# A change to a kernel

A Trainium2 kernel in Tile for eight cores. Each change is traced through the code before it is run; then its result is given, and at the end why.

## The inputs

From the reference program:

~~~python
D_MODEL = 1024
BATCH = 1
SEQ = 2048
DEPTH = 2
N_MIXERS = 2
N_GLA = (DEPTH + 1) // N_MIXERS
N_RWKV = DEPTH // N_MIXERS
GLA_HEADS = 4
GLA_KEY_WIDTH = D_MODEL // 2
GLA_VAL_WIDTH = D_MODEL
GLA_DK = GLA_KEY_WIDTH // GLA_HEADS
GLA_DV = GLA_VAL_WIDTH // GLA_HEADS
GLA_GATE_RANK = 16
GLA_GATE_NORMALIZER = 16.0
GLA_CHUNK = 64
GLA_IN = 2 * GLA_KEY_WIDTH + 2 * GLA_VAL_WIDTH + GLA_GATE_RANK
RWKV_HEAD = 64
RWKV_WIDTH = D_MODEL
RWKV_HEADS = RWKV_WIDTH // RWKV_HEAD
RWKV_DECAY_RANK = 64
RWKV_ICLR_RANK = 64
RWKV_IN = 4 * RWKV_WIDTH + RWKV_DECAY_RANK + RWKV_ICLR_RANK
RMS_EPS = 1e-6
GN_EPS = 64e-5
kernel_name = "hybrid_gla_rwkv7_interleaved"
_first_inputs = setup_float32
_narrow_inputs = setup_float32
~~~

The reference program's inputs, by name, type and shape, before any split over the cores:

~~~text
x: bfloat16 [1, 2048, 1024]
gla_pre_norm: bfloat16 [1, 1024]
gla_w_in: bfloat16 [1, 1024, 3088]
gla_w_alpha_up: bfloat16 [1, 16, 512]
gla_b_alpha: bfloat16 [1, 512]
gla_head_norm: bfloat16 [1, 256]
gla_w_out: bfloat16 [1, 1024, 1024]
gla_post_norm: bfloat16 [1, 1024]
rwkv_pre_norm: bfloat16 [1, 1024]
rwkv_w_in: bfloat16 [1, 1024, 4224]
rwkv_mu: bfloat16 [1, 4224]
rwkv_w0: bfloat16 [1, 1024]
rwkv_w_decay_up: bfloat16 [1, 64, 1024]
rwkv_a0: bfloat16 [1, 1024]
rwkv_w_iclr_up: bfloat16 [1, 64, 1024]
rwkv_k_k: bfloat16 [1, 1024]
rwkv_k_a: bfloat16 [1, 1024]
rwkv_r_k: bfloat16 [1, 16, 64]
rwkv_ln_w: bfloat16 [1, 1024]
rwkv_ln_b: bfloat16 [1, 1024]
rwkv_w_out: bfloat16 [1, 1024, 1024]
rwkv_post_norm: bfloat16 [1, 1024]
~~~

## The kernel

This version passes the check below. Parts that the changes do not touch are left out, as marked.

~~~python
from concourse import mybir
import concourse.bass as bass
from contextlib import nullcontext
from itertools import chain
ACT = mybir.ActivationFunctionType
ALU = mybir.AluOpType
BF = mybir.dt.bfloat16
F32 = mybir.dt.float32
U8 = mybir.dt.uint8
RG8 = [list(range(8))]
SHARD = ("core_a", "core_b", "hbm")
NRING = 9
EM05 = 0.6065306597126334
LN256 = 5.545177444479562
def input_shard_spec():
    return {"x": (None, SHARD, None)}
def kernel(tc, ins, outs):
    nc = tc.nc
    V, S, G, T = nc.vector, nc.scalar, nc.gpsimd, nc.tensor
    pid = nc.partition_id()
    with (
        tc.sbuf_pool(name="cst", bufs=1) as cst,
        tc.sbuf_pool(name="wk", bufs=2) as wk,
        tc.sbuf_pool(name="ring", bufs=NRING) as ring,
        tc.psum_pool(name="pw", bufs=8) as pwk,
    ):
        def ct(name, shape, dt=BF):
            return cst.tile(shape, dt, name=name)
        def pa(dt=F32):
            return pwk.tile([128, 512], F32, name="pwf", tag="pw")
        def pw(dt=F32):
            if dt is BF:
                return pwk.tile([128, 1024], BF, name="pwb", tag="pw")
            return pwk.tile([128, 512], F32, name="pwf", tag="pw")
        def act_set(nm):
            return tc.keep_in_program_order(S.preload_act_table_set(nm))
        gpcm = tc.sbuf_pool(name="gla", bufs=1, reuse_waits="tile")
        gp = gpcm.__enter__()
        xs = gp.tile([128, 2, 1024], BF, name="xs")
        gwd = ins["gla_w_in"][0].rearrange("(k p) c -> p k c", p=128)
        rwd = ins["rwkv_w_in"][0].rearrange("(k p) c -> p k c", p=128)
        gwo_d = ins["gla_w_out"][0].rearrange("(k p) c -> p k c", p=128)
        rwo_d = ins["rwkv_w_out"][0].rearrange("(k p) c -> p k c", p=128)
        order = [("g", gwd, c) for c in (512, 1024, 1536, 0, 2048, 2560)] + [("go", gwo_d, c) for c in (0, 512)]
        order += [("r", rwd, c) for c in (1024, 1536, 0, 2048, 3072, 512, 2560, 3584)] + [("ro", rwo_d, c) for c in (0, 512)]
        wtile = {}
        nxt = [0]
        def prefetch(k):
            for _ in range(k):
                if nxt[0] < len(order):
                    nm, src, c = order[nxt[0]]
                    t = ring.tile([128, 8, 512], BF, name="wg", tag="wg")
                    nc.sync.dma_start(out=t[:], in_=src[:, :, c:c + 512])
                    wtile[nm, c] = t
                    nxt[0] += 1
        def wsl(nm, k, c, n):
            return wtile[nm, c // 512 * 512][:, k, c % 512:c % 512 + n]
        for n in range(2):
            nc.sync.dma_start(out=xs[:, n, :], in_=ins["x"][0, n * 128:(n + 1) * 128, :])
        prow0 = gp.tile([10, 128], BF, name="prow0")
        nc.scalar.dma_start(out=prow0[0:8, :], in_=ins["gla_pre_norm"][0].rearrange("(n p) -> n p", p=128))
        nc.scalar.dma_start(out=prow0[8:10, :], in_=ins["gla_head_norm"][0].rearrange("(n p) -> n p", p=128))
        gad = gp.tile([128, 8, 16], BF, name="gad")
        nc.sync.dma_start(out=gad[:], in_=gwd[:, :, 3072:3088])
        wau = gp.tile([17, 512], BF, name="wau")
        nc.scalar.dma_start(out=wau[0:16, :], in_=ins["gla_w_alpha_up"][0])
        nc.scalar.dma_start(out=wau[16:17, :], in_=ins["gla_b_alpha"][0:1, :])
        prefetch(6)
        prow = gp.tile([89, 128], BF, name="prow")
        off = {"gpre": 0, "hn": 8}
        o = 10
        for nm, src, k in (
            ("gpre2", ins["rwkv_pre_norm"][0], 8), ("mu", ins["rwkv_mu"][0], 33),
            ("a0", ins["rwkv_a0"][0], 8), ("kk", ins["rwkv_k_k"][0], 8), ("ka", ins["rwkv_k_a"][0], 8),
            ("rk", ins["rwkv_r_k"][0].flatten(), 8), ("lnw", ins["rwkv_ln_w"][0], 8), ("lnb", ins["rwkv_ln_b"][0], 8),
        ):
            nc.sync.dma_start(out=prow[o - 10:o - 10 + k, :], in_=src.rearrange("(n p) -> n p", p=128))
            off[nm] = o
            o += k
        prefetch(2)
        gpost = ct("gpost", [128, 1024])
        gpost2 = ct("gpost2", [128, 1024])
        wdu = ct("wdu", [65, 1024])
        wic = ct("wic", [128, 1024])
        rwl = ct("rwl", [128, 8, 128])
        def rstd_of(ss, n, nm, eps=1e-6):
            k = ss.shape[-1]
            l = wk.tile([128, k], F32, name=nm + "l")
            S.activation(out=l[:], in_=ss, func=ACT.Ln, scale=1.0 / n, bias=eps)
            r = wk.tile([128, k], F32, name=nm + "r")
            S.activation(out=r[:], in_=l[:], func=ACT.Exp, scale=-0.5)
            return r
        ident = ct("ident", [128, 128])
        G.memset(ident[:], 1.0)
        G.affine_select(out=ident[:], in_=ident[:], compare_op=ALU.is_equal, fill=0.0, base=0, pattern=[[-1, 128]], channel_multiplier=1)
        pc = ct("pc", [128, 99], F32)
        adT = gp.tile([17, 256], BF, name="adT")
        G.memset(adT[:], 1.0)
        def P(nm, i):
            return pc[:, off[nm] + i:off[nm] + i + 1]
        def gain_evac(dst, ps, nm):
            p8 = ps[:].rearrange("p (d t) -> p d t", d=8)
            V.tensor_tensor(out=dst[:, 0:4, :], in0=p8[:, 0:4, :], in1=pc[:, off[nm]:off[nm] + 4].unsqueeze(2).to_broadcast([128, 4, 128]), op=ALU.mult)
            for d in range(4, 8):
                S.activation(out=dst[:, d, :], in_=p8[:, d, :], func=ACT.Copy, scale=P(nm, d))
        junk = gp.tile([128, 1024], BF, name="junk")
        ss1 = gp.tile([128, 2], F32, name="ss1")
        hh = gp.tile([128, 2, 1024], BF, name="hh")
        hT = gp.tile([128, 8, 256], BF, name="hT")
        act_set("natural_log_exp_and_others")
        V.scalar_tensor_tensor(out=junk[:], in0=xs[:, 0, :], scalar=1.0, in1=xs[:, 0, :], op0=ALU.mult, op1=ALU.mult, accum_out=ss1[:, 0:1])
        S.activation(out=hh[:, 1, :], in_=xs[:, 1, :], func=ACT.Square, accum_out=ss1[:, 1:2])
        rs = rstd_of(ss1[:], 1024, "r1")
        for n in range(2):
            V.tensor_scalar(out=hh[:, n, :], in0=xs[:, n, :], scalar1=rs[:, n:n + 1], scalar2=None, op0=ALU.mult)
        pps = pw(BF)
        T.transpose(pps[0:128, 0:10], prow0[:], ident[0:10, 0:10])
        V.tensor_copy(out=pc[:, 0:10], in_=pps[:, 0:10])
        for n in range(2):
            ps = pw(BF)
            for d in range(8):
                T.transpose(ps[:, d * 128:(d + 1) * 128], hh[:, n, d * 128:(d + 1) * 128], ident[:])
            gain_evac(hT[:, :, n * 128:(n + 1) * 128], ps, "gpre")
        ps = pw()
        for k in range(8):
            T.matmul(ps[0:16, 0:256], lhsT=gad[:, k, :], rhs=hT[:, k, :], start=k == 0, stop=k == 7)
        V.tensor_copy(out=adT[0:16, :], in_=ps[0:16, 0:256])
        gtri = ct("gtri", [128, 3, 128])
        mle = gtri[:, 1, :]
        mgt = gtri[:, 2, :]
        mlt = ct("mlt", [128, 128])
        G.memset(gtri[:], 1.0)
        G.memset(mlt[:], 1.0)
        G.affine_select(out=mle, in_=mle, compare_op=ALU.is_ge, fill=0.0, base=0, pattern=[[1, 128]], channel_multiplier=-1)
        G.affine_select(out=mgt, in_=mgt, compare_op=ALU.is_gt, fill=0.0, base=0, pattern=[[-1, 128]], channel_multiplier=1)
        G.affine_select(out=mlt[:], in_=mlt[:], compare_op=ALU.is_gt, fill=0.0, base=0, pattern=[[1, 128]], channel_multiplier=-1)
        V.tensor_scalar(out=gtri[0:64, 0, :], in0=gtri[0:64, 1, :], scalar1=-1.0, scalar2=None, op0=ALU.add)
        V.tensor_copy(out=gtri[64:128, 0, :], in_=gtri[64:128, 1, :])
        rtri = ct("rtri", [128, 3, 128])
        G.memset(rtri[:], 0.0)
        mask5 = ct("mask5", [128, 320])
        istk = ct("istk", [128, 128])
        G.memset(istk[:], 0.0)
        blk = ct("blk", [128, 128])
        G.memset(blk[:], 0.0)
        selz = ct("selz", [128, 32])
        G.memset(selz[:], 0.0)
        for h in range(2):
            r = slice(64 * h, 64 * h + 64)
            for i, m in enumerate((mle, mlt[:], mgt)):
                V.tensor_copy(out=rtri[r, i, r], in_=m[r, r])
            for i, (m, sg) in enumerate(((mlt[:], -1.0), (mle, 1.0), (mlt[:], -1.0), (mle, 1.0), (mgt, -1.0))):
                V.tensor_scalar(out=mask5[r, 64 * i:64 * i + 64], in0=m[r, r], scalar1=sg, scalar2=None, op0=ALU.mult)
            V.tensor_copy(out=istk[r, 0:64], in_=ident[r, r])
            G.memset(blk[r, r], 1.0)
            G.memset(selz[r, 14 + h:15 + h], 1.0)
        nident = ct("nident", [128, 128])
        V.tensor_scalar(out=nident[:], in0=ident[:], scalar1=-1.0, scalar2=None, op0=ALU.mult)
        cmat = ct("cmat", [128, 128])
        V.scalar_tensor_tensor(out=cmat[:], in0=blk[:], scalar=-1.0 / 64, in1=ident[:], op0=ALU.mult, op1=ALU.add)
        bones = ct("bones", [128, 128])
        V.tensor_scalar(out=bones[:], in0=blk[:], scalar1=0.5, scalar2=None, op0=ALU.mult)
        bsel = ct("bsel", [16, 8, 128])
        G.memset(bsel[:], 1.0)
        G.affine_select(out=bsel[:].rearrange("p j (h f) -> p j h f", h=2), in_=bsel[:].rearrange("p j (h f) -> p j h f", h=2), compare_op=ALU.is_equal, fill=0.0, base=0,
                        pattern=[[-2, 8], [-1, 2], [0, 64]], channel_multiplier=1)
        gmask = gp.tile([128, 4, 128], U8, name="gmask")
        for h in range(4):
            V.tensor_copy(out=gmask[:, h, :], in_=mle)
        lmt = ct("lmt", [128, 8, 8], F32)
        G.memset(lmt[:], 1.0)
        G.affine_select(out=lmt[:], in_=lmt[:], compare_op=ALU.is_ge, fill=0.0, base=-1, pattern=[[1, 8], [-1, 8]], channel_multiplier=0)
        lms = ct("lms", [128, 1, 8], F32)
        V.tensor_copy(out=lms[:], in_=lmt[:, bass.ds(pid, 1), :])
        pen = ct("pen", [128, 1, 8], F32)
        V.tensor_scalar(out=pen[:], in0=lms[:], scalar1=-1.0, scalar2=1e4, op0=ALU.add, op1=ALU.mult)
        atts = [gp.tile([128, 4, 128], BF, name=f"att{n}") for n in range(2)]
        for n in range(2):
            G.memset(atts[n][:], 0.0)
        wdt = ct("wdt", [65, 256])
        G.memset(wdt[:], 1.0)
        hrec = ct("hrec", [128, 9, 8])
        G.memset(hrec[:, 0, :], 0.0)
        G.memset(wic[0:64, :], 0.0)
        def late_params():
            pps = pw(BF)
            T.transpose(pps[0:128, 0:89], prow[:], ident[0:89, 0:89])
            V.tensor_copy(out=pc[:, 10:99], in_=pps[:, 0:89])
            V.tensor_scalar(out=omu, in0=pc[:, off["mu"]:off["mu"] + 33], scalar1=-1.0, scalar2=1.0, op0=ALU.mult, op1=ALU.add)
            V.tensor_scalar(out=oka, in0=pc[:, off["ka"]:off["ka"] + 8], scalar1=-1.0, scalar2=1.0, op0=ALU.mult, op1=ALU.add)
            V.tensor_scalar(out=hlnw, in0=pc[:, off["lnw"]:off["lnw"] + 8], scalar1=0.5, scalar2=None, op0=ALU.mult)
            V.tensor_scalar(out=hlnb, in0=pc[:, off["lnb"]:off["lnb"] + 8], scalar1=0.5, scalar2=None, op0=ALU.mult)
            V.tensor_scalar(out=ha0, in0=pc[:, off["a0"]:off["a0"] + 8], scalar1=0.5, scalar2=None, op0=ALU.mult)
            V.tensor_scalar(out=hhn, in0=pc[:, off["hn"]:off["hn"] + 2], scalar1=0.5, scalar2=None, op0=ALU.mult)
        der = ct("der", [128, 72], F32)
        omu, oka, hlnw, hlnb, hhn, ha0 = der[:, 0:33], der[:, 33:41], der[:, 41:49], der[:, 49:57], der[:, 57:59], der[:, 59:67]
        x1 = ct("x1", [128, 2, 1024], F32)
        h2T = ct("h2T", [128, 8, 257])
        hsnd = ct("hsnd", [128, 8])
        if True:
            kT = gp.tile([128, 4, 256], BF, name="kT")
            qT = gp.tile([128, 4, 256], BF, name="qT")
            def feat_proj(base, dst, sc, h2):
                ps = pa()
                for hq in range(2):
                    h = 2 * h2 + hq
                    for k in range(8):
                        T.matmul(ps[:, hq * 256:(hq + 1) * 256], lhsT=wsl("g", k, base + h * 128, 128), rhs=hT[:, k, :], start=k == 0, stop=k == 7)
                V.tensor_scalar(out=dst[:, 2 * h2:2 * h2 + 2, :], in0=ps[:].rearrange("p (a b) -> p a b", a=2), scalar1=sc, scalar2=None, op0=ALU.mult)
            vt = gp.tile([128, 2, 1024], BF, name="vt")
            def v_proj(n, hf):
                ps = pa()
                for k in range(8):
                    T.matmul(ps[:], lhsT=hT[:, k, n * 128:(n + 1) * 128], rhs=wsl("g", k, 1024 + hf * 512, 512), start=k == 0, stop=k == 7)
                (V.tensor_copy if hf else S.copy)(out=vt[:, n, hf * 512:(hf + 1) * 512], in_=ps[:])
            feat_proj(512, kT, 1.0, 0)
            ls = gp.tile([128, 2, 512], BF, name="ls")
            for n in range(2):
                ps = pw()
                T.matmul(ps[:], lhsT=adT[:, n * 128:(n + 1) * 128], rhs=wau[:], start=True, stop=True)
                az = gp.tile([128, 512], F32, name="az", bufs=2)
                S.activation(out=az[:], in_=ps[:], func=ACT.Abs)
                S.activation(out=az[:], in_=az[:], func=ACT.Exp, scale=-1.0)
                l1 = gp.tile([128, 512], F32, name="l1", bufs=2)
# ... lines 225 to 227 left out
            EQ = gp.tile([128, 4, 256], BF, name="EQ")
            EK = gp.tile([128, 4, 256], BF, name="EK")
            EI = gp.tile([128, 4, 256], BF, name="EI")
            EE = gp.tile([128, 4, 256], BF, name="EE")
            dl = gp.tile([128, 2, 4], F32, name="dl")
            edl = gp.tile([128, 2, 4], F32, name="edl")
            def cums(n, ty):
# ... lines 235 to 242 left out
                elif ty == 1:
                    V.tensor_scalar(out=dl[:, n, :], in0=p4[:, :, 127], scalar1=1.0 / 16, scalar2=None, op0=ALU.mult)
                    S.activation(out=EI[:, :, tsl], in_=p4, func=ACT.Exp, scale=1.0 / 16)
                else:
                    S.activation(out=EE[:, :, tsl], in_=p4, func=ACT.Exp, scale=1.0 / 16)
                    V.tensor_tensor(out=EE[:, :, tsl], in0=kT[:, :, tsl], in1=EE[:, :, tsl], op=ALU.mult)
# ... lines 249 to 254 left out
            dsnd = gp.tile([128, 4], F32, name="dsnd")
            V.tensor_tensor(out=dsnd[:], in0=dl[:, 0, :], in1=dl[:, 1, :], op=ALU.add)
            drcv = gp.tile([128, 8, 4], F32, name="drcv")
            with tc.collective(replica_groups=RG8, shared_outs=[drcv[:]], sems=1) as cc:
                (sem,) = cc.sems
                inc = cc.remote_dma_broadcast_einops(drcv[:], dsnd[:], remote_sem=sem, repeat="R p f -> S p R f")
                cc.wait_inc(sem, inc, acquire=[drcv[:]])
            v_proj(0, 1)
            kendt = gp.tile([128, 2, 512], BF, name="kendt")
            for n in range(2):
                ps = pw(BF)
                for h in range(4):
                    T.transpose(ps[:, h * 128:(h + 1) * 128], EE[:, h, n * 128:(n + 1) * 128], ident[:])
                (V.tensor_copy if n else S.copy)(out=kendt[:, n, :], in_=ps[:, 0:512])
            v_proj(1, 1)
            S0 = gp.tile([128, 4, 256], BF, name="S0")
            snd = gp.tile([128, 1024], BF, name="snd")
            for h2 in range(2):
                for n in range(2):
# ... lines 274 to 277 left out
                    if n == 0:
                        S.copy(out=S0[:, 2 * h2:2 * h2 + 2, :], in_=ps[:].rearrange("p (a b) -> p a b", a=2))
                    else:
                        for hq in range(2):
                            h = 2 * h2 + hq
                            V.scalar_tensor_tensor(out=snd[:, h * 256:(h + 1) * 256], in0=S0[:, h, :], scalar=edl[:, 1, h:h + 1], in1=ps[:, hq * 256:(hq + 1) * 256], op0=ALU.mult, op1=ALU.add)
            rcv = gp.tile([128, 8, 1024], BF, name="rcv")
            with tc.collective(replica_groups=RG8, shared_outs=[rcv[:]], sems=1) as cc:
                (sem,) = cc.sems
                inc = cc.remote_dma_broadcast_einops(rcv[:], snd[:], remote_sem=sem, repeat="R p f -> S p R f")
                cc.wait_inc(sem, inc, acquire=[rcv[:]])
            V.tensor_copy(out=gpost[:, 0:1], in_=snd[:, 1023:1024])
            nc.sync.dma_start(out=gpost[:], in_=ins["gla_post_norm"][0:1, :].to_broadcast([128, 1024]))
            nc.sync.dma_start(out=rwl[:], in_=rwd[:, :, 4096:4224])
            nc.sync.dma_start(out=wdu[0:64, :], in_=ins["rwkv_w_decay_up"][0])
            nc.sync.dma_start(out=wdu[64:65, :], in_=ins["rwkv_w0"][0:1, :])
            nc.sync.dma_start(out=wic[64:128, :], in_=ins["rwkv_w_iclr_up"][0])
            nc.sync.dma_start(out=gpost2[:], in_=ins["rwkv_post_norm"][0:1, :].to_broadcast([128, 1024]))
            prefetch(1)
            feat_proj(0, qT, 128 ** -0.5, 0)
# ... lines 298 to 300 left out
            dlm = gp.tile([128, 4, 16], F32, name="dlm")
            V.memset(dlm[:], 0.0)
            dlm2 = gp.tile([128, 4, 16], F32, name="dlm2")
# ... lines 304 to 309 left out
            dE = gp.tile([128, 4, 8], F32, name="dE")
# ... lines 311 to 317 left out
            sgt = gp.tile([128, 2, 1024], BF, name="sgt")
            act_set("exp_and_others")
            dg = gp.tile([128, 28, 128], BF, name="dg")
            def gate_proj(n, hf):
                ps = pa()
                for k in range(8):
                    T.matmul(ps[:], lhsT=hT[:, k, n * 128:(n + 1) * 128], rhs=wsl("g", k, 2048 + hf * 512, 512), start=k == 0, stop=k == 7)
                th = gp.tile([128, 512], F32, name="az", bufs=2)
                S.activation(out=th[:], in_=ps[:], func=ACT.Tanh, scale=0.5)
                V.scalar_tensor_tensor(out=sgt[:, n, hf * 512:(hf + 1) * 512], in0=th[:], scalar=1.0, in1=ps[:], op0=ALU.add, op1=ALU.mult)
# ... lines 328 to 342 left out
            for n in (1, 0):
                for h2 in range(2):
                    ps = pa()
                    oacc[n, h2] = ps
                    for hq in range(2):
                        h = 2 * h2 + hq
                        T.matmul(ps[:, hq * 256:(hq + 1) * 256], lhsT=atts[n][:, h, :], rhs=vt[:, n, h * 256:(h + 1) * 256], start=hq == 0, stop=False, skip_group_check=True)
            Sin0 = gp.tile([128, 4, 256], BF, name="Sin0")
            Sin1 = gp.tile([128, 4, 256], BF, name="Sin1")
# ... lines 352 to 361 left out
            og = gp.tile([128, 2, 1024], BF, name="og")
            ogT = gp.tile([128, 8, 256], BF, name="ogT")
            sso = gp.tile([128, 2, 4], F32, name="sso")
            ssy = gp.tile([128, 2, 2], F32, name="ssy")
            ssx = gp.tile([128, 2, 2], F32, name="ssx")
            def o_tile(n):
                tsl = slice(n * 128, (n + 1) * 128)
                Sin = Sin1 if n else Sin0
                for h in range(4):
                    ps = oacc[n, h // 2]
                    T.matmul(ps[:, (h % 2) * 256:(h % 2 + 1) * 256], lhsT=EI[:, h, tsl], rhs=Sin[:, h, :], start=False, stop=True, skip_group_check=True)
                for h in range(4):
                    src = oacc[n, h // 2][:, (h % 2) * 256:(h % 2 + 1) * 256]
                    j2 = wk.tile([128, 256], BF, name="j2")
# ... lines 376 to 389 left out
                yield
                yps = [pa(), pa()]
                zt = []
                for hf in range(2):
# ... lines 394 to 396 left out
                    j3 = wk.tile([128, 512], BF, name="j3")
                    S.activation(out=j3[:], in_=yps[hf][:], func=ACT.Square, accum_out=ssy[:, n, hf:hf + 1])
                    z = gp.tile([128, 512], F32, name="l1", bufs=2)
                    V.tensor_tensor(out=z[:], in0=yps[hf][:], in1=gpost[:, fs], op=ALU.mult)
                    zt.append(z)
                sy = wk.tile([128, 1], F32, name="sy")
# ... lines 403 to 409 left out
                sx = wk.tile([128, 1], F32, name="sx")
# ... lines 411 to 419 left out
                if n == 1:
                    V.tensor_copy(out=hsnd[:], in_=h2T[:, :, 256])
                    with tc.collective(replica_groups=RG8, shared_outs=[hrec[:]], sems=1) as cc:
                        (sem,) = cc.sems
                        inc = cc.remote_dma_broadcast_einops(hrec[:, 1:9, :], hsnd[:], remote_sem=sem, repeat="R p f -> S p R f")
                        cc.wait_inc(sem, inc, acquire=[hrec[:]])
            def run(gens, stag):
                live, tick, gens = [], 0, list(gens)
                while gens or live:
                    if gens and tick % stag == 0:
                        live.append(gens.pop(0))
                    for g in list(live):
                        try:
                            next(g)
                        except StopIteration:
                            live.remove(g)
                    tick += 1
            run([o_tile(1), o_tile(0)], 1)
            act_set("exp_and_others")
            prefetch(2)
            V.tensor_copy(out=h2T[:, :, 0:1], in_=hrec[:, bass.ds(pid, 1), :].rearrange("p a b -> p b a"))
        gpcm.__exit__(None, None, None)
        with tc.sbuf_pool(name="rwkv", bufs=1, reuse_waits="tile") as rp:
            def lerp(c, dst, dve=False):
                ps = pa()
                for k in range(8):
                    T.matmul(ps[:, 0:257], lhsT=rwl[:, k, :] if c == 32 else wsl("r", k, c * 128, 128), rhs=h2T[:, k, :], start=k == 0, stop=k == 7)
                t = wk.tile([128, 256], F32, name="lt", bufs=3)
                if dve:
                    V.tensor_scalar(out=t[:], in0=ps[:, 0:256], scalar1=P("mu", c), scalar2=None, op0=ALU.mult)
                else:
                    S.activation(out=t[:], in_=ps[:, 0:256], func=ACT.Copy, scale=P("mu", c))
                V.scalar_tensor_tensor(out=dst, in0=ps[:, 1:257], scalar=omu[:, c:c + 1], in1=t[:], op0=ALU.mult, op1=ALU.add)
            wa = rp.tile([128, 256], BF, name="wa")
            sig = rp.tile([128, 2, 1024], BF, name="sig")
            aT = rp.tile([128, 8, 256], BF, name="aT")
            kr = rp.tile([128, 8, 256], BF, name="kr")
            bonr = rp.tile([128, 8, 128], BF, name="bonr")
            for j in range(8):
                V.tensor_scalar(out=bonr[:, j, :], in0=bones[:], scalar1=P("rk", j), scalar2=None, op0=ALU.mult)
            Bt = rp.tile([128, 8, 256], BF, name="Bt")
            Ct = rp.tile([128, 8, 256], BF, name="Ct")
            RP = rp.tile([128, 8, 4, 64], BF, name="RP")
            Y0 = rp.tile([128, 8, 4, 64], BF, name="Y0")
            snd2 = [rp.tile([128, 4, 128], BF, name=f"snd2{h}") for h in range(2)]
            rcv2 = [None, None]
            def send_states(h):
                rcv2[h] = ring.tile([128, 8, 4, 128], BF, name="rcv2", tag="wg")
                with tc.collective(replica_groups=RG8, shared_outs=[rcv2[h][:]], sems=1) as cc:
                    (sem,) = cc.sems
                    inc = cc.remote_dma_broadcast_einops(rcv2[h][:].rearrange("p r j s -> p r (j s)"), snd2[h][:].rearrange("p j s -> p (j s)"), remote_sem=sem, repeat="R p f -> S p R f")
                    cc.wait_inc(sem, inc, acquire=[rcv2[h][:]])
            def state_prefix(h, ST):
                rc = rcv2[h]
# ... lines 474 to 484 left out
            with tc.sbuf_pool(name="rtmp", bufs=2, reuse_waits="tile") as tp:
                def w(nm, shape, dt=BF, bufs=2):
                    return tp.tile(shape, dt, name=nm, bufs=bufs)
# ... lines 488 to 491 left out
                def head_pair(j):
# ... lines 493 to 497 left out
                    EP = w("EP", [128, 3, 256])
                    EN = w("EN", [128, 256])
# ... lines 500 to 515 left out
                    AR = w("AR", [128, 3, 256], bufs=4)
# ... lines 517 to 530 left out
                    SC = w("SC", [128, 2, 2, 320], bufs=4)
                    PP = w("PP", [128, 4, 192], bufs=4)
# ... lines 533 to 555 left out
                    TK = w("TK", [128, 2, 3, 128], bufs=4)
# ... lines 557 to 565 left out
                    th2 = w("th2", [128, 256])
                    with tc.issue_after(exp_set[0].ins) if j < 2 else nullcontext():
                        S.activation(out=th2[:], in_=gT[:], func=ACT.Tanh, scale=0.5)
                    sg2 = w("sg2", [128, 256])
# ... lines 570 to 575 left out
                    for lv in range(1, 7):
                        if lv == 1:
                            nxtP = PP
                        elif lv < 6:
                            nxtP = w("PP", [128, 4, 192], bufs=4)
                        else:
                            nxtP = w("TT", [128, 4, 64], bufs=2)
                        for n in range(2):
                            ps = pw()
                            for hd in range(2):
                                u = 2 * n + hd
                                for e in range(2):
# ... lines 588 to 591 left out
                                    if lv == 1:
                                        T.matmul(ps[op, b + 64:b + 128], lhsT=Pl[u][op, :], rhs=Pt[u][op, :], start=True, stop=True)
                                    else:
                                        lo = 64 if lv < 5 else 128
                                        T.matmul(ps[op, b + lo:b + 192], lhsT=Pl[u][op, :], rhs=PP[op, u, lo:192], start=True, stop=False, skip_group_check=True)
                                        T.matmul(ps[op, b + 128:b + 192], lhsT=istk[op, 0:64], rhs=PP[op, u, 128:192], start=False, stop=True, skip_group_check=True)
                            p2 = ps[:, 0:384].rearrange("p (a b) -> p a b", a=2)
                            us = slice(2 * n, 2 * n + 2)
                            cp = S.copy if n == 0 or lv % 2 else V.tensor_copy
                            if lv == 1:
                                cp(out=nxtP[:, us, 0:128], in_=p2[:, :, 0:128])
                            elif lv < 5:
                                cp(out=nxtP[:, us, :], in_=p2)
                            elif lv == 5:
                                cp(out=nxtP[:, us, :].rearrange("p a (c b) -> p a c b", c=3)[:, :, 0:3:2, :], in_=p2.rearrange("p a (c b) -> p a c b", c=3)[:, :, 0:3:2, :])
                            else:
                                cp(out=nxtP[:, us, :], in_=p2[:, :, 128:192])
                        if lv == 2:
# ... lines 610 to 617 left out
                        PP = nxtP
# ... lines 619 to 622 left out
                    TT = PP
# ... lines 624 to 626 left out
                            u = 2 * n + hd
                            for e in range(2):
                                op = slice(64 * e, 64 * e + 64)
                                T.matmul(ps[op, u * 128:u * 128 + 128], lhsT=TT[op, u, :], rhs=X0[op, n, hd, :], start=True, stop=True)
                    X = w("X", [128, 4, 128])
                    S.copy(out=X[:], in_=ps[:].rearrange("p (a b) -> p a b", a=4))
                    zh = zhs[j % 2]
                    yield
                    RGt = w("RGt", [128, 4, 2, 64])
                    for e in range(2):
                        ps = pw()
                        kp = slice(64 * e, 64 * e + 64)
                        for n in range(2):
                            for hd in range(2):
                                u = 2 * n + hd
                                op = slice(64 * hd, 64 * hd + 64)
                                hs = slice(64 * hd, 64 * hd + 64)
                                W_, Z_ = X[kp, u, 0:64], X[kp, u, 64:128]
                                b_, v_, k_ = TK[kp, n, 0, hs], TK[kp, n, 1, hs], TK[kp, n, 2, hs]
                                AbT, AkT = SC[kp, n, hd, 64:128], SC[kp, n, hd, 192:256]
                                q = n * 256
                                T.matmul(ps[op, q:q + 64], lhsT=W_, rhs=AbT, start=True, stop=True)
                                T.matmul(ps[op, q + 64:q + 128], lhsT=W_, rhs=b_, start=True, stop=True)
                                T.matmul(ps[op, q + 128:q + 192], lhsT=b_, rhs=Z_, start=True, stop=False)
                                T.matmul(ps[op, q + 128:q + 192], lhsT=k_, rhs=v_, start=False, stop=True)
                                T.matmul(ps[op, q + 192:q + 256], lhsT=Z_, rhs=AbT, start=True, stop=False)
                                T.matmul(ps[op, q + 192:q + 256], lhsT=v_, rhs=AkT, start=False, stop=True)
                        p3 = ps[:].rearrange("p (n s) -> p n s", n=2)
                        V.tensor_tensor(out=RGt[:].rearrange("p (n e) a t -> p n e a t", e=2)[:, :, e, :, :], in0=p3[:, :, 0:128].rearrange("p n (a t) -> p n a t", a=2),
                                        in1=AR[:].rearrange("p a (n e t) -> p n e a t", e=2, n=2)[:, :, e, 1:3, :], op=ALU.add)
                        S.copy(out=zh[:].rearrange("p (n e) s -> p n e s", e=2)[:, :, e, 64:128], in_=p3[:, :, 128:192])
                        S.copy(out=Y0[:, j, :, :].rearrange("p (n e) s -> p n e s", e=2)[:, :, e, :], in_=p3[:, :, 192:256])
                    yield
                    PQ = istk[:]
                    py = pa()
                    for c in range(4):
                        ps = pa()
                        for hd in range(2):
                            op = slice(64 * hd, 64 * hd + 64)
                            if c < 3:
                                T.matmul(ps[op, 0:128], lhsT=RGt[op, c, 1, :], rhs=PQ[op, :], start=True, stop=True)
                            else:
                                T.matmul(ps[op, 0:64], lhsT=PQ[op, 0:64], rhs=RGt[op, c, 1, :], start=True, stop=True)
                                T.matmul(ps[op, 64:128], lhsT=RGt[op, c, 1, :], rhs=PQ[op, 64:128], start=True, stop=True)
                            if c > 0:
                                T.matmul(py[op, (c - 1) * 128:(c - 1) * 128 + 64], lhsT=PQ[op, 0:64], rhs=RGt[op, c, 0, :], start=True, stop=True)
                                T.matmul(py[op, (c - 1) * 128 + 64:c * 128], lhsT=PQ[op, 64:128], rhs=RGt[op, c, 0, :], start=True, stop=True)
                        if c < 3:
                            PQn = w("PQ", [128, 128], bufs=4)
                            dst = PQn[:]
                        else:
                            dst = snd2[j // 4][:, j % 4, :]
                        V.tensor_tensor(out=dst, in0=ps[:, 0:128], in1=zh[:, c, :], op=ALU.add)
                        PQ = dst
                        if c < 3:
                            yield
                    py3 = py[:, 0:384].rearrange("p (c s) -> p c s", c=3)
                    S.copy(out=RP[:, j, 1:4, :], in_=py3[:, :, 0:64])
                    G.tensor_copy(out=RP[:, j, 0, :], in_=RGt[:, 0, 0, :])
                    V.tensor_tensor(out=Y0[:, j, 1:4, :], in0=py3[:, :, 64:128], in1=Y0[:, j, 1:4, :], op=ALU.add)
                    if j % 4 == 3:
                        send_states(j // 4)
                yps = {}
                ygs = {}
                STs = {}
                def half_prefix(h):
                    ST = ring.tile([128, 8, 4, 64], BF, name="ST", tag="wg")
                    yield from state_prefix(h, ST)
                    STs[h] = ST
                def idle(k):
                    for _ in range(k):
                        yield
                def half_y(h):
                    ST = STs[h]
                    if h == 0:
                        act_set("natural_log_exp_and_others")
                    ybuf = ring.tile([128, 16, 256], BF, name="ybuf", tag="wg")
                    yT, yC, yg = ybuf[:, 0:4, :], ybuf[:, 4:8, :], ybuf[:, 8:12, :]
                    ygs[h] = yg
                    sin = ybuf[:, 12:13, :].rearrange("p a (b c) -> p a b c", b=4)
                    V.tensor_copy(out=sin, in_=ST[:, bass.ds(pid, 1), :, :])
                    yield
                    var = pa()
                    for q in range(2):
                        js = slice(4 * h + 2 * q, 4 * h + 2 * q + 2)
                        ys = slice(2 * q, 2 * q + 2)
                        ps = pw()
                        for jj in range(2):
                            j = 2 * q + jj
                            for hd in range(2):
                                op = slice(64 * hd, 64 * hd + 64)
                                T.matmul(ps[op, jj * 256:jj * 256 + 256], lhsT=sin[op, 0, j, :], rhs=RP[op, 4 * h + j, :, :].rearrange("p a b -> p (a b)"), start=True, stop=True)
                        V.tensor_tensor(out=yT[:, ys, :], in0=ps[:].rearrange("p (a b) -> p a b", a=2), in1=Y0[:, js, :, :].rearrange("p a b c -> p a (b c)"), op=ALU.add)
                    yield
                    for q in range(2):
                        ys = slice(2 * q, 2 * q + 2)
                        S.activation(out=yg[:, ys, :], in_=yT[:, ys, :], func=ACT.Square)
                        for jj in range(2):
                            j = 2 * q + jj
                            T.matmul(var[0:16, 0:256], lhsT=selz[:, 14 - 2 * (4 * h + j):30 - 2 * (4 * h + j)], rhs=yg[:, j, :], start=j == 0, stop=j == 3)
                    yield
                    V.tensor_tensor(out=yC[:], in0=yT[:], in1=Ct[:, 4 * h:4 * h + 4, :], op=ALU.mult)
                    vl = rp.tile([16, 256], F32, name="vl")
                    S.activation(out=vl[:], in_=var[0:16, 0:256], func=ACT.Ln, scale=1.0 / 64, bias=64e-5)
                    vr = ybuf[0:16, 13, :]
                    S.activation(out=vr, in_=vl[:], func=ACT.Exp, scale=-0.5)
                    yield
                    for q in range(2):
                        js = slice(4 * h + 2 * q, 4 * h + 2 * q + 2)
                        ys = slice(2 * q, 2 * q + 2)
                        ps = pw()
                        for jj in range(2):
                            T.matmul(ps[:, jj * 256:jj * 256 + 256], lhsT=bsel[:, 4 * h + 2 * q + jj, :], rhs=vr, start=True, stop=True)
                        V.tensor_tensor(out=yC[:, ys, :], in0=ps[:].rearrange("p (a b) -> p a b", a=2), in1=yC[:, ys, :], op=ALU.mult)
                        V.tensor_tensor(out=yg[:, ys, :], in0=yC[:, ys, :], in1=Bt[:, js, :], op=ALU.add)
                        yield
                def out_proj(h):
                    for n in range(2):
                        for hf in range(2):
                            if h == 0:
                                yps[n, hf] = pa()
                            for k in range(4):
                                T.matmul(yps[n, hf][:], lhsT=ygs[h][:, k, n * 128:(n + 1) * 128], rhs=wsl("ro", 4 * h + k, hf * 512, 512), start=h == 0 and k == 0, stop=h == 1 and k == 3)
                                if h == 0 and k % 2:
                                    yield
                lerp(32, wa[:], dve=True)
                S.activation(out=wdt[0:64, :], in_=wa[0:64, :], func=ACT.Tanh)
                n2 = pw()
                def k_lerp(j):
                    lerp(8 + j, kr[:, j, :], dve=j % 2 == 0)
                    ksq = wk.tile([128, 256], BF, name="ksq")
                    S.activation(out=ksq[:], in_=kr[:, j, :], func=ACT.Square, scale=P("kk", j))
                    T.matmul(n2[0:16, 0:256], lhsT=selz[:, 14 - 2 * j:30 - 2 * j], rhs=ksq[:], start=j == 0, stop=j == 7)
                k_lerp(0)
                for hf in range(2):
                    for n in range(2):
                        ps = pw()
                        T.matmul(ps[:], lhsT=wdt[:, n * 128:(n + 1) * 128], rhs=wdu[:, hf * 512:(hf + 1) * 512], start=True, stop=True)
                        th = rp.tile([128, 512], F32, name="sth", bufs=2)
                        S.activation(out=th[:], in_=ps[:], func=ACT.Tanh, scale=0.5)
                        V.tensor_scalar(out=sig[:, n, hf * 512:(hf + 1) * 512], in0=th[:], scalar1=0.5, scalar2=0.5, op0=ALU.mult, op1=ALU.add)
                    k_lerp(1 + hf)
                for j2 in range(4):
                    ps = pw()
                    th = rp.tile([128, 512], F32, name="sth", bufs=2)
                    for jj in range(2):
                        j = 2 * j2 + jj
                        T.matmul(ps[:, jj * 256:jj * 256 + 256], lhsT=wic[:, j * 128:(j + 1) * 128], rhs=wa[:], start=True, stop=True)
                        S.activation(out=th[:, jj * 256:jj * 256 + 256], in_=ps[:, jj * 256:jj * 256 + 256], func=ACT.Tanh, bias=ha0[:, j:j + 1], scale=0.5)
                    V.tensor_scalar(out=aT[:, 2 * j2:2 * j2 + 2, :], in0=th[:].rearrange("p (a b) -> p a b", a=2), scalar1=0.5, scalar2=0.5, op0=ALU.mult, op1=ALU.add)
                    k_lerp(3 + j2)
                act_set("natural_log_exp_and_others")
                k_lerp(7)
                prefetch(2)
                gens = [head_pair(j) for j in range(8)]
                for g in gens[:2]:
                    next(g)
                n2s = rp.tile([16, 256], F32, name="n2s")
                V.tensor_scalar(out=n2s[:], in0=n2[0:16, 0:256], scalar1=1e-24, scalar2=None, op0=ALU.max)
                S.activation(out=n2s[:], in_=n2s[:], func=ACT.Ln, scale=65536.0)
                rnb = rp.tile([16, 256], BF, name="rnb")
                S.activation(out=rnb[:], in_=n2s[:], func=ACT.Exp, scale=-0.5, bias=LN256)
                exp_set = [act_set("exp_and_others")]
                run(gens + [chain(idle(7), half_prefix(0), half_y(0))], 3)
            with tc.sbuf_pool(name="tail", bufs=1, reuse_waits="tile") as up:
                run([half_prefix(1), out_proj(0)], 1)
                run([half_y(1)], 1)
                run([out_proj(1)], 1)
                fin = up.tile([128, 2, 1024], BF, name="fin")
                ss2 = up.tile([128, 2, 2], F32, name="ss2")
                for n in range(2):
                    zt = []
                    for hf in range(2):
                        fs = slice(hf * 512, (hf + 1) * 512)
                        j3 = wk.tile([128, 512], BF, name="j3")
                        S.activation(out=j3[:], in_=yps[n, hf][:], func=ACT.Square, accum_out=ss2[:, n, hf:hf + 1])
                        z = up.tile([128, 512], F32, name="z", bufs=4)
                        V.tensor_tensor(out=z[:], in0=yps[n, hf][:], in1=gpost2[:, fs], op=ALU.mult)
                        zt.append(z)
                    sy = wk.tile([128, 1], F32, name="sy")
                    V.tensor_tensor(out=sy[:], in0=ss2[:, n, 0:1], in1=ss2[:, n, 1:2], op=ALU.add)
                    ry = rstd_of(sy[:], 1024, "ry")
                    for hf in range(2):
                        fs = slice(hf * 512, (hf + 1) * 512)
                        V.scalar_tensor_tensor(out=fin[:, n, fs], in0=zt[hf][:], scalar=ry[:], in1=x1[:, n, fs], op0=ALU.mult, op1=ALU.add)
                    ev = [ring.tile([128, 8, 512], BF, name="ev", tag="wg") for _ in range(2)]
                    with tc.collective(replica_groups=RG8, shared_outs=[ev[0][:], ev[1][:]], sems=1) as cc:
                        (sem,) = cc.sems
                        inc = 0
                        for hf in range(2):
                            inc += cc.remote_dma_broadcast_einops(ev[hf][:], fin[:, n, hf * 512:(hf + 1) * 512], remote_sem=sem, repeat="R p f -> S p R f")
                        cc.wait_inc(sem, inc, acquire=[ev[0][:], ev[1][:]])
                    for hf in range(2):
                        nc.sync.dma_start(out=outs[0][0].rearrange("(r n p) f -> p n r f", n=2, p=128)[:, n, :, hf * 512:(hf + 1) * 512], in_=ev[hf][:])
~~~

## The check

Each version is built for the chip and then run in the instruction-level simulator with its race detector on. The run must end, and the outputs must be finite and agree with the reference within bounds. A version can fail by a data race, a semaphore race, a deadlock, NaN or inf, wrong values, a read of memory that it has not written, or a refusal by the build. The simulator fills memory that was never written with NaN and refuses most reads of bytes that still belong to an earlier tile. Tile gives a tile its slot at its first write; tiles of one tag take their slots in the order in which the code first writes them, while other ready work may be reordered; a deadlock over slots is found when the kernel is built. The race detector takes semaphore waits and drains, with what follows from them, as order. Queue order serves between TensorE's matmuls and transposes, except in the row-tile case below; on another engine it does not order a compute instruction's write after an earlier compute instruction's read, whatever the distance. It also counts as data races, when nothing orders them, two engines on one PSUM bank and 32-partition quadrant, reads included; two matmuls from different row tiles of one tiling mode into one bank and quadrant; and two Pool instructions in which different Q7 cores both read or both write the same 16 partitions, the cores being counted from each operand's start partition. A wait on an engine's compute instruction covers its earlier compute instructions. Most reads of SBUF or PSUM bytes last written under another tensor's name are refused, padding included.

## Change 1, to the kernel above

~~~diff
--- before.py
+++ after.py
@@ -1,5 +1,6 @@
 from concourse import mybir
 import concourse.bass as bass
+from concourse.libnrt import PhysicalAddress, get_dma_mask_from_physical, logical_to_physical_core_id
 from contextlib import nullcontext
 from itertools import chain
 ACT = mybir.ActivationFunctionType
@@ -10,6 +11,7 @@
 RG8 = [list(range(8))]
 SHARD = ("core_a", "core_b", "hbm")
 NRING = 9
+NARM = 512
 EM05 = 0.6065306597126334
 LN256 = 5.545177444479562
 def input_shard_spec():
@@ -809,12 +811,27 @@
                     for hf in range(2):
                         fs = slice(hf * 512, (hf + 1) * 512)
                         V.scalar_tensor_tensor(out=fin[:, n, fs], in0=zt[hf][:], scalar=ry[:], in1=x1[:, n, fs], op0=ALU.mult, op1=ALU.add)
-                    ev = [ring.tile([128, 8, 512], BF, name="ev", tag="wg") for _ in range(2)]
-                    with tc.collective(replica_groups=RG8, shared_outs=[ev[0][:], ev[1][:]], sems=1) as cc:
-                        (sem,) = cc.sems
-                        inc = 0
+                ev = {(n, hf): ring.tile([128, 8, 512], BF, name="ev", tag="wg") for n in range(2) for hf in range(2)}
+                with tc.collective(replica_groups=RG8, shared_outs=[e[:] for e in ev.values()], sems=2) as cc:
+                    for arm in tc.SwitchCoreId([mybir.EngineType.Pool], n=NARM):
+                        r = arm.logical % 8
+                        node = arm.pa.node_id
+                        dst = logical_to_physical_core_id(arm.logical % 128 - r, node)
+                        if r == 0:
+                            cc.wait_entry_barrier(synchronizes=[ev[0, 0][:]])
+                            inc = 0
+                            for q in range(1, 8):
+                                inc += 2 * bin(get_dma_mask_from_physical(logical_to_physical_core_id(arm.logical % 128 + q, node), dst)).count("1")
+                            for n in range(2):
+                                cc.wait_inc(cc.sems[n], inc, acquire=[ev[n, 0][:], ev[n, 1][:]])
+                        else:
+                            pa0 = PhysicalAddress.from_phys(dst, node_id=node)
+                            for n in range(2):
+                                for hf in range(2):
+                                    cc.remote_dma(ev[n, hf][:, r, :], fin[:, n, hf * 512:(hf + 1) * 512], remote_sem=cc.sems[n], pid=pa0.pnc, routing_id=pa0.rid,
+                                                  dma_engine_mask=get_dma_mask_from_physical(arm.pa.phys, dst))
+                with tc.If(pid == 0):
+                    for n in range(2):
+                        nc.sync.dma_start(out=outs[0][0, n * 128:(n + 1) * 128, :], in_=fin[:, n, :])
                         for hf in range(2):
-                            inc += cc.remote_dma_broadcast_einops(ev[hf][:], fin[:, n, hf * 512:(hf + 1) * 512], remote_sem=sem, repeat="R p f -> S p R f")
-                        cc.wait_inc(sem, inc, acquire=[ev[0][:], ev[1][:]])
-                    for hf in range(2):
-                        nc.sync.dma_start(out=outs[0][0].rearrange("(r n p) f -> p n r f", n=2, p=128)[:, n, :, hf * 512:(hf + 1) * 512], in_=ev[hf][:])
+                            nc.sync.dma_start(out=outs[0][0].rearrange("(r n p) f -> p n r f", n=2, p=128)[:, n, 1:8, hf * 512:(hf + 1) * 512], in_=ev[n, hf][:, 1:8, :])
~~~

### Trace

1. Hunks in order.
 - Import: three names from `concourse.libnrt` for physical core ids and DMA masks. No memory.
 - `NARM = 512`: the number of arms in the new switch.
 - The `ev` pair per `n` (tag "wg") becomes a dictionary of four `ev` tiles, made after the `for n` loop. Each is [128, 8, 512] bf16.
 - Two collectives with one semaphore each become one collective with `sems=2` and all four tiles in `shared_outs`.
 - The all-to-all broadcast becomes a switch on Pool. Rank 0 waits; ranks 1 to 7 send two halves for each `n` into `ev[n, hf][:, r, :]` on rank 0.
 - The store becomes conditional: `tc.If(pid == 0)` stores its own rows from `fin` and the others from `ev[..., 1:8, :]`.

2. Slots. One `ev` tile takes 8*512*2 = 8192 bytes per partition, the same as a `wg` tile, so the tag's slot size is unchanged. The ring has nine slots. Does having four `ev` live at once, instead of two per collective, close a cycle? Tiles of the tag near the end are the weights "r" and "ro", then `rcv2`, `ST`, `ybuf`, then `ev`. The "ro" weights and `ybuf` are last read by `run([out_proj(1)], 1)`, whose matmuls fill `yps`; `fin` derives from `yps`. Those readers need nothing from `ev`, so every older slot comes free without the collective having run. Four tiles fit in nine slots. The question closes: no holder of a slot waits on an `ev`.

3. Addresses and shapes of the sends. Trip r = 1, n = 0, hf = 0: source `fin[:, 0, 0:512]` is [128, 512] and destination `ev[0, 0][:, 1, :]` is [128, 512]. Middle trip r = 4, n = 1, hf = 0: `fin[:, 1, 0:512]` goes to `ev[1, 0][:, 4, :]`. Last trip r = 7, n = 1, hf = 1: `fin[:, 1, 512:1024]` goes to `ev[1, 1][:, 7, :]`. Seven senders write seven disjoint columns of each tile; no two writes overlap. The destination is in SBUF and the source is in SBUF, which DMA may access; PSUM is not touched.

4. Who is the destination? `dst = logical_to_physical_core_id(arm.logical % 128 - r, node)`. For arm 5: r = 5, and 5 - 5 = 0. For arm 0: 0. For arm 13: r = 5, and 13 - 5 = 8, the first core of its own group of eight. For arm 511: 511 % 128 = 127, r = 7, giving 120 on the arm's node. Every arm names the base of its group, consistent with `RG8` when the eight cores begin at a multiple of eight.

5. Semaphore counts. Rank 0 computes `inc` as the sum over q = 1..7 of 2 * popcount(mask(q to dst)). A sender q issues two DMAs, hf = 0 and 1, on `cc.sems[n]`, each with `dma_engine_mask=get_dma_mask_from_physical(arm.pa.phys, dst)`. Source and destination arguments match between the two sides, and both use two transfers per `n`. If each engine in the mask posts one increment, the total is exactly `inc`. The Trainium skill's DMA page says each participating engine's last descriptor is a strongly ordered +1 that lands after that engine's data, so only the full total means that everything landed. The wait asks for that full total. Can an early count from one sender stand for another's data? No: the total equals the sum of all, so it is reached only when each has finished. The two values of `n` use separate semaphores, so transfers for n = 1 cannot fill the count for n = 0.

6. Readiness of the receiver. Could a send land in rank 0's slot while an old `ybuf` or weight is still being read there? The collective lists all four tiles in `shared_outs`, and a collective has ready signals for which its peers wait. Rank 0 issues no send, and so takes the barrier explicitly: `cc.wait_entry_barrier(synchronizes=[ev[0, 0][:]])`. Ranks 1 to 7 have no such line, only `cc.remote_dma`. The explicit call on the arm that sends nothing reads as the counterpart of a barrier that the send takes by itself. The printed code does not show the inside of `cc.remote_dma`, so this remains a residual risk, with no line that shows a missing wait. That `synchronizes` names one tile concerns rank 0's own barrier wait; the acquisition for reading is done by `acquire=[ev[n, 0][:], ev[n, 1][:]]` for each `n`, covering all four.

7. Source bytes. `fin[:, n, fs]` is written by VectorE for n = 0 and 1, both halves, before the collective in program order. The sends on Pool's queue are a cross-engine read; Tile tracks `fin` and places the wait. After the collective nothing overwrites `fin`. The local stores in the If only read it.

8. The store. With `pid == 0`: n = 0 stores `fin[:, 0, :]` to rows 0..127, and n = 1 to rows 128..255. In the view "(r n p) f -> p n r f" these are r = 0. The remainder is `[:, n, 1:8, hf*512:(hf+1)*512]`, shape [128, 7, 512], from `ev[n, hf][:, 1:8, :]`, also [128, 7, 512]. Rows covered: 2*128 + 7*2*128 = 2048, each once. `ev[..., 0, :]` is never written on rank 0; does anything read it? The slice starts at 1, so no unwritten column is read. On ranks 1 to 7 `ev` is not written locally, and the If keeps those cores from reading it.

9. Order between receive and store. The wait runs on Pool; the stores are on `nc.sync`. `acquire` marks `ev` as produced by that wait, so the Sync DMAs depend on the Pool instruction. Because the If is scheduled as a unit and its reads of `ev` depend on that `acquire`, its reads stay behind the switch. DMA access from Sync to SBUF and DRAM is legal, and no dtype changes beyond what the replaced line had: `fin` and `ev` are both BF.

10. Outputs on the other cores. Previously every core stored the whole output; now only core 0 does. Is an output of cores 1 to 7 compared? `input_shard_spec` shards only x; the printed code declares nothing about outputs. If each core's copy were checked, seven would hold unwritten DRAM and give NaN. If one full output is read from core 0, all 2048 rows are there. Nothing printed decides it; the gather is built specifically around a single owner of the complete output.

11. Removed waits. The two old `cc.wait_inc` calls protected the old `ev` stores; each has a successor on rank 0. Ranks 1 to 7 no longer wait for data, and they no longer receive any. No rank waits on a semaphore that nobody increments: rank 0's waits are fed by seven senders, and the senders need rank 0's readiness, which step 2 shows does not depend on them. No cycle.

12. Weighing. No race, count error, slot cycle or bad index follows from the printed lines. The riskiest new access is the remote write into `ev[n, hf][:, r, :]` on rank 0, closed on the reading side by `cc.wait_inc(cc.sems[n], inc, acquire=[...])` with the exact total, and on the entry side by the collective's `shared_outs` and barrier. The remaining doubts are the single-core output and the barrier inside the raw send. The forecast is that the version passes.

Verdict before the run: it passes the check (chance of passing: 63 in 100).

### Result

The version passed the check.

## Why change 1 passed

A near version read memory that it had not written, or went out of bounds:

~~~text
concourse.bass_interp.WorkerFailure: Worker process crashed during simulation: 2 (exit code 1), 3 (exit code 1), 7 (exit code 1), 8 (exit code 1)
Worker 2 raised RuntimeError: Attempt to read data for sbuf tensor ev_4668 (id: 470) accessed memory that's potentially conflicting with
- wg_897 (line 54, id: 131)
(The other workers' errors are in this exception's `raised`, and on stderr.)
~~~

From that version to this one:

~~~diff
--- before.py
+++ after.py
@@ -831,6 +831,7 @@
                                     cc.remote_dma(ev[n, hf][:, r, :], fin[:, n, hf * 512:(hf + 1) * 512], remote_sem=cc.sems[n], pid=pa0.pnc, routing_id=pa0.rid,
                                                   dma_engine_mask=get_dma_mask_from_physical(arm.pa.phys, dst))
-                for n in range(2):
-                    nc.scalar.dma_start(out=outs[0][0, n * 128:(n + 1) * 128, :], in_=fin[:, n, :])
-                    for hf in range(2):
-                        nc.sync.dma_start(out=outs[0][0].rearrange("(r n p) f -> p n r f", n=2, p=128)[:, n, 1:8, hf * 512:(hf + 1) * 512], in_=ev[n, hf][:, 1:8, :])
+                with tc.If(pid == 0):
+                    for n in range(2):
+                        nc.sync.dma_start(out=outs[0][0, n * 128:(n + 1) * 128, :], in_=fin[:, n, :])
+                        for hf in range(2):
+                            nc.sync.dma_start(out=outs[0][0].rearrange("(r n p) f -> p n r f", n=2, p=128)[:, n, 1:8, hf * 512:(hf + 1) * 512], in_=ev[n, hf][:, 1:8, :])
~~~

The sends all go to one core. Each arm computes `dst` as the first core of its group of eight, and only the `r == 0` arm announces `cc.wait_inc(..., acquire=[ev[n, 0][:], ev[n, 1][:]])`. Cores with `r` from 1 to 7 receive nothing into their own `ev`, so on them these slots keep the bytes of earlier `wg` tiles.

The store reading `ev[n, hf][:, 1:8, :]` is therefore the riskiest access. `with tc.If(pid == 0):` runs it only on the core that the seven senders fill. The slice starts at 1, so column 0, which nobody sends, is never read, and the rows of core 0 come from `fin`.

The near version made these stores on every core. There the announcement gives no protection: a dependent after the join waits for the largest count over the arms, and the join pads the other arms up to it, so the wait is met without data. Worker 2's message names exactly this read, `ev_4668` conflicting with `wg_897`; the three other crashed workers' errors are not printed. That version also issued the `fin` store from `nc.scalar`, which the message does not concern.

The rule comes from the check: most reads of bytes that still belong to another tile are refused.

The trace in hindsight. Step 8 decided it: "the If keeps those cores from reading it", with the slice from 1 and 256 + 7*256 = 2048 rows. The near version's message confirms that hazard.

Step 9 is false in "The wait runs on Pool" and "depend on the Pool instruction": `cc.wait_inc` by default executes nothing, and the later reads of `ev` themselves wait for the count.

Step 6 guessed that a raw send takes the entry barrier by itself, and step 10 guessed at which output is compared. In this check no race was reported and the store by core 0 alone was accepted; what makes a raw send wait for the receiver is still not printed. The pass settles neither for a chip.

To carry over. When an all-to-all exchange becomes a gather to one core, check that every later read of the receive buffer runs only on that core and only over the slices that were sent; an announced count met through the join's padding brings no data.
